# Expert-row ring of nine slots with positions counted across blocks, and the scratch arena cut from eighteen tiles to fourteen

A Trainium2 kernel in raw Bass, reviewed for correctness before it was run.

## The reference

~~~python
import math
import jax, jax.numpy as jnp
from jax import lax
import numpy as np
D_MODEL = 1024
BATCH = 1
SEQ = 1024
DEPTH = 1
ATTN_HEADS = 8
ATTN_KV_HEADS = 2
ATTN_HEAD_DIM = 64
WINDOW = 128
ATTN_BLOCK = 128
ROPE_THETA = 10000.0
DN_HEADS = 4
DN_HEAD_DIM = 128
DN_CONV = 4
DN_CHUNK = 64
ATTN_Q = ATTN_HEADS * ATTN_HEAD_DIM
ATTN_KV = ATTN_KV_HEADS * ATTN_HEAD_DIM
DN_DIM = DN_HEADS * DN_HEAD_DIM
MIX_WIDTH = ATTN_Q + DN_DIM
SPLITS = (ATTN_Q, ATTN_KV, ATTN_KV, DN_DIM, DN_DIM, DN_DIM, DN_HEADS, DN_HEADS, DN_DIM)
IN_WIDTH = ATTN_Q + 2 * ATTN_KV + 4 * DN_DIM + 2 * DN_HEADS
PEER_HEADS = 8
PEER_N_KEYS = 128
PEER_N_EXPERTS = PEER_N_KEYS * PEER_N_KEYS
PEER_QUERY_DIM = 256
PEER_TOPK = 16
PEER_TOKEN_BLOCK = 128
DEEPNORM_ALPHA = (2.0 * DEPTH) ** 0.25
DEEPNORM_BETA = (8.0 * DEPTH) ** -0.25
LN_EPS = 1e-5
RMS_EPS = 1e-6
L2_EPS = 1e-6
NEG_INF = -1e30
kernel_name = 'hymba_swa_sink_gdn_peer_deepnorm'
def layer_norm(x, g, b):
    xf = x.astype(jnp.float32)
    mu = jnp.mean(xf, axis=-1, keepdims=True)
    var = jnp.mean(jnp.square(xf - mu), axis=-1, keepdims=True)
    return ((xf - mu) * lax.rsqrt(var + LN_EPS) * g.astype(jnp.float32) + b.astype(jnp.float32)).astype(x.dtype)
def rope(x, positions):
    half = x.shape[-1] // 2
    inv_freq = ROPE_THETA ** (-jnp.arange(half, dtype=jnp.float32) / half)
    ang = positions.astype(jnp.float32)[..., None] * inv_freq
    cos = jnp.cos(ang)[:, :, None, :]
    sin = jnp.sin(ang)[:, :, None, :]
    xf = x.astype(jnp.float32)
    x1, x2 = xf[..., :half], xf[..., half:]
    return jnp.concatenate([x1 * cos - x2 * sin, x2 * cos + x1 * sin], axis=-1).astype(x.dtype)
def sliding_window_sink_attention(q, k, v, sinks):
    B, T, _, hd = q.shape
    L = ATTN_BLOCK
    nb = T // L
    G = ATTN_HEADS // ATTN_KV_HEADS
    qb = q.reshape(B, nb, L, ATTN_KV_HEADS, G, hd)
    def with_prev(a):
        ab = a.reshape(B, nb, L, ATTN_KV_HEADS, hd)
        prev = jnp.pad(ab[:, :-1], ((0, 0), (1, 0), (0, 0), (0, 0), (0, 0)))
        return jnp.concatenate([prev, ab], axis=2)
    kb, vb = with_prev(k), with_prev(v)
    s = jnp.einsum('bnqhgd,bnkhd->bnhgqk', qb, kb, preferred_element_type=jnp.float32) * (hd ** -0.5)
    blk = jnp.arange(nb)[:, None] * L
    qpos = blk + jnp.arange(L)[None, :]
    kpos = blk - L + jnp.arange(2 * L)[None, :]
    delta = qpos[:, :, None] - kpos[:, None, :]
    allowed = (delta >= 0) & (delta < WINDOW) & (kpos[:, None, :] >= 0)
    s = jnp.where(allowed[None, :, None, None], s, NEG_INF)
    sink_col = jnp.broadcast_to(
        sinks.astype(jnp.float32).reshape(1, 1, ATTN_KV_HEADS, G, 1, 1), s.shape[:-1] + (1,))
    p = jax.nn.softmax(jnp.concatenate([s, sink_col], axis=-1), axis=-1)[..., :-1]
    o = jnp.einsum('bnhgqk,bnkhd->bnqhgd', p.astype(v.dtype), vb)
    return o.reshape(B, T, ATTN_HEADS * hd)
def causal_short_conv(x, w):
    K, C = w.shape
    y = lax.conv_general_dilated(
        x, w[:, None, :].astype(x.dtype), window_strides=(1,), padding=[(K - 1, 0)],
        dimension_numbers=('NWC', 'WIO', 'NWC'), feature_group_count=C)
    return jax.nn.silu(y)
def gated_delta_rule(q, k, v, g, beta):
    B, H, T, dk = q.shape
    dv = v.shape[-1]
    C = DN_CHUNK
    N = T // C
    q = q * (dk ** -0.5)
    q, k, v = (a.reshape(B, H, N, C, a.shape[-1]) for a in (q, k, v))
    g, beta = (a.reshape(B, H, N, C) for a in (g, beta))
    gc = jnp.cumsum(g, axis=-1)
    causal = jnp.tril(jnp.ones((C, C), dtype=bool))
    strict = jnp.tril(jnp.ones((C, C), dtype=bool), -1)
    diff = gc[..., :, None] - gc[..., None, :]
    decay = jnp.where(causal, jnp.exp(jnp.where(causal, diff, 0.0)), 0.0)
    k_beta = k * beta[..., None]
    a_mat = jnp.where(strict, jnp.einsum('bhnid,bhnjd->bhnij', k_beta, k) * decay, 0.0)
    eye = jnp.eye(C, dtype=q.dtype)
    rhs = jnp.concatenate([v * beta[..., None], k_beta * jnp.exp(gc)[..., None]], axis=-1)
    sol = lax.linalg.triangular_solve(eye + a_mat, rhs, left_side=True, lower=True, unit_diagonal=True)
    u, w = sol[..., :dv], sol[..., dv:]
    qk = jnp.einsum('bhnid,bhnjd->bhnij', q, k) * decay
    q_dec = q * jnp.exp(gc)[..., None]
    k_dec = k * jnp.exp(gc[..., -1:] - gc)[..., None]
    g_last = jnp.exp(gc[..., -1])
    def step(S, xs):
        qk_i, qd_i, kd_i, u_i, w_i, gl_i = xs
        v_new = u_i - jnp.einsum('bhid,bhde->bhie', w_i, S)
        o_i = jnp.einsum('bhid,bhde->bhie', qd_i, S) + jnp.einsum('bhij,bhje->bhie', qk_i, v_new)
        S = S * gl_i[..., None, None] + jnp.einsum('bhid,bhie->bhde', kd_i, v_new)
        return S, o_i
    xs = tuple(jnp.moveaxis(a, 2, 0) for a in (qk, q_dec, k_dec, u, w, g_last))
    S0 = jnp.zeros((B, H, dk, dv), q.dtype)
    _, o = lax.scan(step, S0, xs)
    return jnp.moveaxis(o, 0, 2).reshape(B, H, T, dv)
def l2_normalize(a):
    return a * lax.rsqrt(jnp.sum(jnp.square(a), axis=-1, keepdims=True) + L2_EPS)
def hybrid_mixer(x, positions, w_in, attn_sinks, conv_w, a_log, dt_bias, dn_norm_g, w_out):
    B, T, _ = x.shape
    proj = x @ w_in
    offsets = np.cumsum(SPLITS)[:-1].tolist()
    q_a, k_a, v_a, q_d, k_d, v_d, b_d, a_d, z_d = jnp.split(proj, offsets, axis=-1)
    q_a = rope(q_a.reshape(B, T, ATTN_HEADS, ATTN_HEAD_DIM), positions)
    k_a = rope(k_a.reshape(B, T, ATTN_KV_HEADS, ATTN_HEAD_DIM), positions)
    v_a = v_a.reshape(B, T, ATTN_KV_HEADS, ATTN_HEAD_DIM)
    o_attn = sliding_window_sink_attention(q_a, k_a, v_a, attn_sinks)
    qkv = causal_short_conv(jnp.concatenate([q_d, k_d, v_d], axis=-1), conv_w).astype(jnp.float32)
    q_d, k_d, v_d = jnp.split(qkv, 3, axis=-1)
    to_heads = lambda a: jnp.transpose(a.reshape(B, T, DN_HEADS, DN_HEAD_DIM), (0, 2, 1, 3))
    q_d, k_d, v_d = l2_normalize(to_heads(q_d)), l2_normalize(to_heads(k_d)), to_heads(v_d)
    beta = jnp.transpose(jax.nn.sigmoid(b_d.astype(jnp.float32)), (0, 2, 1))
    g = -jnp.exp(a_log.astype(jnp.float32)) * jax.nn.softplus(
        a_d.astype(jnp.float32) + dt_bias.astype(jnp.float32))
    g = jnp.transpose(g, (0, 2, 1))
    o_dn = jnp.transpose(gated_delta_rule(q_d, k_d, v_d, g, beta), (0, 2, 1, 3))
    o_dn = o_dn * lax.rsqrt(jnp.mean(jnp.square(o_dn), axis=-1, keepdims=True) + RMS_EPS)
    o_dn = o_dn * dn_norm_g.astype(jnp.float32) * jax.nn.silu(
        z_d.reshape(B, T, DN_HEADS, DN_HEAD_DIM).astype(jnp.float32))
    o_dn = o_dn.reshape(B, T, DN_DIM).astype(x.dtype)
    return jnp.concatenate([o_attn, o_dn], axis=-1) @ w_out
def peer_ffn(x, w_query, sub_keys, expert_u, expert_v):
    B, T, D = x.shape
    L = PEER_TOKEN_BLOCK
    K = PEER_TOPK
    xt = x.reshape(-1, L, D)
    def one_block(xb):
        q = (xb @ w_query).reshape(L, PEER_HEADS, 2, PEER_QUERY_DIM // 2)
        s = jnp.einsum('lhpd,hpkd->lhpk', q, sub_keys, preferred_element_type=jnp.float32)
        vals, idx = lax.top_k(s, K)
        cand = (vals[..., 0, :, None] + vals[..., 1, None, :]).reshape(L, PEER_HEADS, K * K)
        cidx = (idx[..., 0, :, None] * PEER_N_KEYS + idx[..., 1, None, :]).reshape(L, PEER_HEADS, K * K)
        best, pos = lax.top_k(cand, K)
        expert = jnp.take_along_axis(cidx, pos, axis=-1)
        gate = jax.nn.softmax(best, axis=-1)
        u = expert_u[expert]
        v = expert_v[expert]
        h = jax.nn.gelu(jnp.einsum('ld,lhkd->lhk', xb, u), approximate=False)
        return jnp.einsum('lhk,lhkd->ld', (h * gate).astype(xb.dtype), v)
    return lax.map(one_block, xt).reshape(B, T, D)
def setup_inputs(seed: int = 0) -> dict:
    key = jax.random.key(seed)
    ks = jax.random.split(key, 20)
    f32 = jnp.float32
    nrm = lambda k, shape, std: jax.random.normal(k, shape, f32) * std
    x = nrm(ks[0], (BATCH, SEQ, D_MODEL), 1.0)
    positions = jnp.broadcast_to(jnp.arange(SEQ, dtype=jnp.int32)[None, :], (BATCH, SEQ))
    w_in = nrm(ks[1], (D_MODEL, IN_WIDTH), D_MODEL ** -0.5)
    attn_sinks = nrm(ks[2], (ATTN_HEADS,), 0.5)
    conv_w = nrm(ks[3], (DN_CONV, 3 * DN_DIM), DN_CONV ** -0.5)
    a_log = jnp.log(jax.random.uniform(ks[4], (DN_HEADS,), f32, 1.0, 16.0))
    dt = jnp.exp(jax.random.uniform(ks[5], (DN_HEADS,), f32, math.log(1e-3), math.log(1e-1)))
    dt_bias = dt + jnp.log(-jnp.expm1(-dt))
    dn_norm_g = 1.0 + nrm(ks[6], (DN_HEAD_DIM,), 0.02)
    w_out = nrm(ks[7], (MIX_WIDTH, D_MODEL), MIX_WIDTH ** -0.5 * DEEPNORM_BETA)
    ln1_g = 1.0 + nrm(ks[8], (D_MODEL,), 0.02)
    ln1_b = nrm(ks[9], (D_MODEL,), 0.02)
    peer_w_query = nrm(ks[10], (D_MODEL, PEER_HEADS * PEER_QUERY_DIM), D_MODEL ** -0.5)
    peer_sub_keys = nrm(ks[11], (PEER_HEADS, 2, PEER_N_KEYS, PEER_QUERY_DIM // 2), (PEER_QUERY_DIM // 2) ** -0.5)
    peer_u = nrm(ks[12], (PEER_N_EXPERTS, D_MODEL), D_MODEL ** -0.5)
    peer_v = nrm(ks[13], (PEER_N_EXPERTS, D_MODEL), DEEPNORM_BETA)
    ln2_g = 1.0 + nrm(ks[14], (D_MODEL,), 0.02)
    ln2_b = nrm(ks[15], (D_MODEL,), 0.02)
    return {'x': x, 'positions': positions, 'w_in': w_in, 'attn_sinks': attn_sinks,
            'conv_w': conv_w, 'a_log': a_log, 'dt_bias': dt_bias, 'dn_norm_g': dn_norm_g,
            'w_out': w_out, 'ln1_g': ln1_g, 'ln1_b': ln1_b, 'peer_w_query': peer_w_query,
            'peer_sub_keys': peer_sub_keys, 'peer_u': peer_u, 'peer_v': peer_v,
            'ln2_g': ln2_g, 'ln2_b': ln2_b}
def reference(x, positions, w_in, attn_sinks, conv_w, a_log, dt_bias, dn_norm_g, w_out,
              ln1_g, ln1_b, peer_w_query, peer_sub_keys, peer_u, peer_v, ln2_g, ln2_b):
    h = x
    for _ in range(DEPTH):
        mix = hybrid_mixer(h, positions, w_in, attn_sinks, conv_w, a_log, dt_bias, dn_norm_g, w_out)
        h = layer_norm(DEEPNORM_ALPHA * h + mix, ln1_g, ln1_b)
        ffn = peer_ffn(h, peer_w_query, peer_sub_keys, peer_u, peer_v)
        h = layer_norm(DEEPNORM_ALPHA * h + ffn, ln2_g, ln2_b)
    return h
_drawn_inputs = setup_inputs
def setup_inputs(seed=0):
    import zlib
    import numpy as np
    out = dict(_drawn_inputs(seed))
    spreads = {}
    factors = {'attn_sinks': 8.0, 'dn_norm_g': 3.142, 'ln2_g': 2.875, 'ln2_b': 2.865}
    for name, (base, spread) in spreads.items():
        noise = np.random.default_rng([zlib.crc32(name.encode()), seed]).standard_normal(out[name].shape)
        drawn = base * np.exp(spread * noise) if base else spread * noise
        out[name] = __import__('jax').numpy.asarray(drawn.astype(out[name].dtype))
    for name, factor in factors.items():
        out[name] = (out[name] * factor).astype(out[name].dtype)
    return out
~~~

## The kernel before

This version passed the check below.

Parts that the change does not touch are left out, as marked.

~~~python
import math
from contextlib import ExitStack
import numpy as np
import concourse.bass as bass
from concourse import mybir
from concourse.alu_op_type import AluOpType as ALU
ACT = mybir.ActivationFunctionType
AX = mybir.AxisListType
F32, I32, U32 = mybir.dt.float32, mybir.dt.int32, mybir.dt.uint32
P = 128
SEQ, D = 1024, 1024
NB = SEQ // P
KT = D // P
HEADS, KV, HD = 8, 2, 64
GROUP = HEADS // KV
HALF = HD // 2
DH, DK = 4, 128
CHUNK = 64
TAPS = 4
PH, KEYS, TOPK = 8, 128, 16
LISTS = 2 * PH
SLOTS = PH * TOPK
ALPHA = 2.0 ** 0.25
LN_EPS, RMS_EPS, L2_EPS = 1e-5, 1e-6, 1e-6
NEG = -1e30
LOWEST = -3e38
W = 256
IN_CHUNKS = (HEADS * HD + 2 * KV * HD + 4 * DH * DK) // W
OUT_CHUNKS = D // W
Q_CHUNKS = LISTS * P // W
CHUNKS = IN_CHUNKS + OUT_CHUNKS + Q_CHUNKS
RING = 8
PAIRS = SLOTS // 2
SPAN = P // 2
PART = SLOTS // 4
DIAGS = 4
KEPT = (IN_CHUNKS + OUT_CHUNKS + 2, IN_CHUNKS + OUT_CHUNKS + 5)
STREAMED = [c for c in range(CHUNKS) if c not in KEPT]
EARLY = 2 + RING * 2 * D // (KT * W)
KINDS = {"att": (0, 1), "rest": (2,), "conv0": (3, 4), "conv1": (5, 6), "conv2": (7, 8), "z": (9, 10)}
CONV_KINDS, FLAT_KINDS = ("conv0", "conv1", "conv2"), ("att", "rest", "z")
PASS_BANKS = ((5, 3), (4, 0), (1, 2))
# ... lines 43 to 48 left out
HALF_USED, LOAD_OF, LOADS, COPIED, LAST_COPY = {}, {}, [], {}, []
# ... lines 50 to 74 left out
TWO_PI = (6.28125, 2029.0 / 2 ** 20, 2 * math.pi - 6.28125 - 2029.0 / 2 ** 20)
CONSTS = {}
# ... lines 77 to 83 left out
CONST_COLS = _at
# ... lines 85 to 104 left out
EARLIER = dict(
# ... lines 106 to 110 left out
NEXT_IN = ("more1", "sel1", "rest1", "pick1", "top2", "more2", "sel2", "rest2", "pick2", "top3", "more3")
AFTER_IN = ("sel3", "rest3", "pick3")
FRONT = ("rope", "gates", "taps1", "scores", "taps2", "softmax", "turn_p", "att_o", "norms", "decay")
OWN = {name: 1 for name in ("top1",) + NEXT_IN + AFTER_IN}
assert sum(EARLIER.values()) + sum(OWN.values()) == PAIRS and 2 * sum(OWN.values()) <= PART
class Marks:
    def __init__(self, earlier=None, own=None, behind={}):
        self.names, self.behind = list(EARLIER) + list(OWN), behind
        self.earlier, self.own, self.done = earlier, own, sum(OWN.values())
# ... lines 120 to 129 left out
class Signal:
    def __init__(self, sem, per_block, before):
        self.sem, self.per_block, self.before = sem, per_block, before
    def at(self, n, k):
        assert k + self.before > 0
        return self.sem, n * self.per_block + (k + self.before)
def build(nc, io):
    ctx = ExitStack()
    with ctx:
        def sb(name, cols, dt=F32, parts=P):
            return ctx.enter_context(nc.sbuf_tensor(name, [parts, cols], dt))
        def sem(name):
            return ctx.enter_context(nc.semaphore(name))
        def signal(name, per_block=1, before=0):
            return Signal(sem(name), per_block, before)
        bank = [ctx.enter_context(nc.psum_tensor(f"bank{i}", [P, 512], F32)) for i in range(6)]
        expert_sum = [ctx.enter_context(nc.psum_tensor(f"expert_sum{i}", [P, 512], F32)) for i in range(2)]
        const = sb("const", CONST_COLS)
        C = {k: const[:, a:b] for k, (a, b) in CONSTS.items()}
# ... lines 149 to 161 left out
        LN_ROWS = slice(HD, HD + 8)
# ... lines 163 to 171 left out
        xT_even = sb("xT_even", D)
        o_cat = sb("o_cat", D)
        oT = sb("oT", KT * P)
        xT = [xT_even, o_cat]
        x1 = sb("x1", D)
        x_pair = sb("x_pair", 2 * D)
        gate_used = sb("gate_used", SLOTS)
        expert_used = sb("expert_used", SLOTS, U32)
        small = sb("small", 216)
        tiles = 18
        arena = sb("arena", tiles * 512)
        gate = sb("gate", SLOTS)
        h_raw = sb("h_raw", SLOTS)
        diag = sb("diag", DIAGS * SPAN)
        def tile(i, k=1):
            return arena[:, i * 512:(i + k) * 512] if i < tiles else conv[:, (i - tiles) * 512:(i - tiles + k) * 512]
        def by_head(ap, h=DH):
            return ap.rearrange("p (h c) -> p h c", h=h)
        def col(i, k=1):
            return small[:, i:i + k]
        def over_cols(ap, k):
            return ap.unsqueeze(2).to_broadcast([P, ap.shape[1], k])
        def over_heads(ap, h):
            return ap.unsqueeze(1).to_broadcast([P, h, ap.shape[1]])
        S_BETA, S_EB, S_AX, S_NX, S_MN, S_SP, S_G, S_GC, S_GL, S_EGC, S_BG, S_KD = (4 * i for i in range(12))
        S_MAX, S_NMAX, S_SUM, S_SNK, S_DEN, S_RIN = (48 + 8 * i for i in range(6))
        S_SS, S_VE, S_LN, S_R, S_T = (96 + 4 * i for i in range(5))
        S_LN1, S_OUT = 120, 200
        S_GM, S_GS, S_GR = 160, 168, 176
        S_RT = 184
# ... lines 202 to 247 left out
        nT_ready = signal("nT_ready", 1)
        x0_ready = signal("x0_ready", 1)
        sq = signal("sq", 5)
        sq_copied = signal("sq_copied", 5)
        prod = signal("prod", 3)
        prod_added = signal("prod_added", 3)
        turn = signal("turn", 4)
        turn_copied = signal("turn_copied", 4)
        merge = signal("merge", 2)
        merged = signal("merged", 2)
        scaled = signal("scaled", 5)
        solved = signal("solved", 2)
        solved_copied = signal("solved_copied", 2)
        w_state = signal("w_state", 2)
        v_new = signal("v_new", 2)
        o_done = signal("o_done", 2)
        kv_done = signal("kv_done", 2)
        state_new = signal("state_new", 2, before=1)
        o_copied = signal("o_copied", 2)
# ... lines 267 to 280 left out
        x1_T = signal("x1_T", 2)
        x1_Tc = signal("x1_Tc", 2)
        queries_c = signal("queries_c", 4)
        key_scores = signal("key_scores", 4)
        key_scores_c = signal("key_scores_c", 4, before=1)
        best_sub = signal("best_sub", 2)
        best_exp = signal("best_exp", 2)
        gates_out = signal("gates_out", 2)
        late_gates = signal("late_gates", 1)
        gathered = [signal(f"gathered{i}", 16 * len(range(i, SLOTS, RING))) for i in range(RING)]
        dotted = signal("dotted", SLOTS)
        gelued = signal("gelued", PAIRS)
        weighted = signal("weighted", SLOTS)
        rows_staged = signal("rows_staged", 1, before=1)
        diag_ready = signal("diag_ready", SLOTS)
        added = signal("added", SLOTS, before=RING)
        sums_read = signal("sums_read", 1, before=1)
        out_ready = signal("out_ready", 1, before=1)
        staged = signal("staged", 4)
        stored = signal("stored", 16, before=32)
        DVE_STEPS, ACT_STEPS, LN_STEPS = 94, 6, 7
        dve_done = signal("dve_done", DVE_STEPS)
        act_done = signal("act_done", ACT_STEPS)
        dve_out_done = signal("dve_out_done", LN_STEPS)
        act_out_done = signal("act_out_done", 1)
        LN1_G, LN1_B = (bank[0], bank[1]), (bank[5], bank[2])
        LN2_G, LN2_B = (bank[0], bank[1]), (bank[2], bank[4])
        conv3 = [c[:, :].rearrange("p (t c) -> p t c", t=3 * DH) for c in conv_in]
        convo = conv[:, :].rearrange("p (t c) -> p t c", t=3 * DH)
        keysT = k_keys[0:HD, :].rearrange("p (g c) -> p g c", g=KV)
        vrows = v_rows[:, :].rearrange("p (s c) -> p s c", s=2)
        ring3 = ring[:, :].rearrange("p (r c) -> p r c", r=RING)
        A_ROT, A_T = 16, 10
        A_QT = 8
        A_P, A_PT = 0, 4
        A_ATT = 2
        def att_of(m):
            return att_odd[:, :] if m % 2 and m > 1 else arena[:, A_ATT * 512:(A_ATT + 2) * 512]
        def z_of(m):
            return z_odd[:, :] if m % 2 and m > 1 else z[:, :]
        A_SQ = 12
        (A_UG, A_EG, A_DD, A_DI, A_DT, A_A, A_NT, A_E32, A_E64, A_R, A_N2, A_N2T, A_N4,
         A_KBG, A_KDEC, A_VB, A_QKT, A_QDT) = range(tiles)
        A_N4T, A_N8 = tiles + 1, tiles + 2
        A_Z, A_TT, A_U, A_WT, A_VN = A_N2, A_N2T, A_N4, A_N4T, A_N8
        A_N, A_O = A_UG, A_DD
        A_QP, A_S, A_CAND, A_HOT, A_BEST = 0, 4, 8, 12, 14
        best = [arena[:, (A_BEST * 512 + i * LISTS * TOPK):(A_BEST * 512 + (i + 1) * LISTS * TOPK)] for i in range(3)]
        best_v, best_i, best_if = best[0], best[1].bitcast(U32), best[2]
        top = [arena[:, (A_BEST + 2) * 512 + i * SLOTS:(A_BEST + 2) * 512 + (i + 1) * SLOTS] for i in range(6)]
        top_v, top_p, pos_hi, pos_lo, pos_u, pos_v = top[0], top[1].bitcast(U32), top[2], top[3], top[4].bitcast(U32), top[5].bitcast(U32)
        rot = arena[:, A_ROT * 512:A_ROT * 512 + 640].rearrange("p (h c) -> p h c", c=HD)
        rtmp = [arena[:, A_T * 512 + 320 * i:A_T * 512 + 320 * (i + 1)].rearrange("p (h c) -> p h c", c=HALF)
                for i in range(4)]
        positions_in = arena[:, 0:NB].bitcast(I32)
        block = ctx.enter_context(nc.Block())
        setup, late = 16 * 8, 16 * 2
        def kept_chunk(c):
            i = KEPT.index(c)
            return kept[:, i * KT * W:(i + 1) * KT * W]
        def early_place(s):
# ... lines 342 to 354 left out
        def _(sp):
            sp.sem_inc(stored.sem, 32)
            sp.dma_start(xT[0][:, :], io["xT"][0]).then_inc(xT_in[0], 16)
            sp.dma_start(early_place(0), io["weights"][0]).then_inc(early_in[0], 16)
            for dst, src in ((w_ba, io["w_ba"]), (const, io["consts"])):
                sp.dma_start(dst[:, :], src).then_inc(setup_in, 16)
            for c in range(1, CHUNKS):
                if c == IN_CHUNKS:
                    sp.dma_start(x1[:, :], io["x"][0]).then_inc(x_loaded.sem, 16)
                if c in KEPT:
                    sp.dma_start(kept_chunk(c), io["weights"][c]).then_inc(kept_in[KEPT.index(c)], 16)
                    continue
                s = STREAMED.index(c)
                if s >= EARLY:
                    sp.wait_ge(*used(STREAMED[s - EARLY], 0))
                sp.dma_start(early_place(s), io["weights"][c]).then_inc(early_in[s % EARLY], 16)
            def load(g):
                c, _, half = LOADS[g]
# ... lines 373 to 377 left out
                alone(sp)
                sp.dma_start(half_place(g), io["weights"][c][:, half * KT * W // 2:(half + 1) * KT * W // 2]).then_inc(half_in[g % 4], 16)
            def load_xT(m):
                alone(sp)
                sp.dma_start(xT[m % 2][:, :], io["xT"][bass.ds(m, 1), :, :].rearrange("n p c -> (n p) c")).then_inc(xT_in[m % 2], 16)
            for n in range(NB - 1):
                sp.wait_ge(*o_T.at(n, 2))
# ... lines 385 to 392 left out
                alone(sp)
                sp.dma_start(x1[:, :], io["x"][bass.ds(n + 1, 1), :, :].rearrange("n p c -> (n p) c")).then_inc(x_loaded.sem, 16)
                for half in range(2):
                    for c in range(IN_CHUNKS, IN_CHUNKS + OUT_CHUNKS):
                        load(LOAD_OF[c, n + 1, half])
                for c in range(IN_CHUNKS + OUT_CHUNKS, CHUNKS):
                    if c not in KEPT:
                        for half in range(2):
                            load(LOAD_OF[c, n + 1, half])
            sp.wait_ge(*stored.at(NB, 0))
        def ring_free(j):
            before = j - RING if j >= RING else (SLOTS - 1 - (SLOTS - 1 - j) % RING) - SLOTS
            return before + 1
        def arrived(j):
            return 16 * (j // RING + 1)
        @block.gpsimd
        def _(pool):
            def gathers(n, first=0):
                for j in range(first, SLOTS):
                    if j % PART == 0:
                        pool.wait_ge(*staged.at(n, 1 + j // PART))
                        alone(pool)
                    pool.wait_ge(*added.at(n, ring_free(j)))
                    gather(j)
            def gather(j):
                alone(pool)
                pool.indirect_dma_start(
                    out=ring[:, (j % RING) * 2 * D:(j % RING + 1) * 2 * D], out_offset=None, in_=io["uv"],
                    in_offset=bass.IndirectOffsetOnAxis(ap=expert_used[:, j:j + 1], axis=0),
                ).then_inc(gathered[j % RING].sem, 16)
            pool.wait_ge(*staged.at(0, 1))
            for j in range(RING):
                pool.wait_ge(*used(max(c for s, c in enumerate(STREAMED) if s % EARLY == 2 + j), 0))
                gather(j)
            gathers(0, RING)
            for n in range(1, NB):
                gathers(n)
        @block.tensor
        def _(pe):
            ident = C["ident"]
            xTv = [t[:, :].rearrange("p (k c) -> p k c", k=KT) for t in xT]
            oTv = oT[:, :].rearrange("p (k c) -> p k c", k=KT)
            ba = w_ba[:, :].rearrange("p (k c) -> p k c", k=KT)
            sk = sub_keys[:, :].rearrange("p (l c) -> p l c", l=LISTS)
            HALVES = [range(0, KT // 2), range(KT // 2, KT)]
# ... lines 438 to 469 left out
            def channels_out(m, c, outs, act):
                for i, out in enumerate(outs):
                    for half, ks in enumerate(HALVES):
# ... lines 473 to 477 left out
                        if i == 1:
                            half_done(mm)
            def each_head(out, lhsT, rhs):
                for h in range(DH):
                    hs = slice(h * P, (h + 1) * P)
# ... lines 483 to 537 left out
            def pass_steps(n):
                def step(kind, c, m, b, t):
                    if t < 3 and KINDS[kind][0] == c:
                        if t == 0:
                            pe.wait_ge(xT_in[m % 2], 16 * (n + 1 if m % 2 else m // 2 + 1))
                        elif m == n + 1:
                            pe.wait_ge(*out_ready.at(n, 0))
# ... lines 545 to 587 left out
            def attention_turned(n, b):
                pe.wait_ge(*att_out.at(n, 1))
                turn_each(bank[b], o_cat[:, 0:512]).then_inc(o_T.sem, 1)
            def half_out(n):
                pe.wait_ge(*o_Tc.at(n, 1))
# ... lines 593 to 611 left out
            def gate_sums(n):
                pe.wait_ge(*g_ready.at(n, 2))
                pe.matmul(bank[1][:, 0:DH], C["upto"], col(S_G, DH), start=True, stop=True)
                pe.matmul(bank[1][:, DH:2 * DH], C["same64"], col(S_G, DH), start=True, stop=True).then_inc(g_sums.sem, 1)
                pe.matmul(bank[0][:, :], ones, tile(A_UG), start=True, stop=True).then_inc(g_sums.sem, 1)
            def front(n, mark):
                pe.wait_ge(in_copied, LAST_COPY[n])
# ... lines 619 to 637 left out
            def mix(n, mark, turn_over, early=False):
# ... lines 639 to 646 left out
                if not early:
                    pe.wait_ge(*half_added.at(n, 1))
                each_head(bank[5], kn, kn).then_inc(ktok.sem, 1)
                pe.wait_ge(*o_Tc.at(n, 1))
                turn_each(bank[4], vn).then_inc(ktok.sem, 1)
                each_head(bank[2], kn, qn).then_inc(ktok.sem, 1)
                mark("kk")
                spare(early, 2)
                pe.wait_ge(*a_ready.at(n, 1))
                pe.wait_ge(*decays.at(n, 2))
                turn_each(bank[0], tile(A_A)).then_inc(aT.sem, 1)
                mark("aT")
                spare(early, 1)
                if early:
                    pe.wait_ge(*copied("z", 0))
                pe.wait_ge(*nT_ready.at(n, 1))
                each_head(bank[1], tile(A_NT), tile(A_N)).then_inc(sq.sem, 1)
                pe.wait_ge(*scaled.at(n, 2))
                each_head(bank[3], tile(A_N), tile(A_NT)).then_inc(sq.sem, 1)
                mark("pow2")
                spare(early, 1)
                pe.wait_ge(*sq_copied.at(n, 2))
                pe.wait_ge(*scaled.at(n, 3))
                each_head(bank[4], tile(A_N2T), tile(A_N2)).then_inc(sq.sem, 1)
                each_head(bank[5], tile(A_N2), tile(A_N2T)).then_inc(sq.sem, 1)
                pe.wait_ge(*x0_ready.at(n, 1))
                each_head(bank[0], tile(A_N2), tile(A_R)).then_inc(prod.sem, 1)
                mark("pow4")
                spare(early, 1)
                pe.wait_ge(*sq_copied.at(n, 4))
                each_head(bank[1], tile(A_N4T), tile(A_N4)).then_inc(sq.sem, 1)
                pe.wait_ge(*prod_added.at(n, 1))
                each_head(bank[3], tile(A_N4), tile(A_R)).then_inc(prod.sem, 1)
                mark("pow8")
                spare(early, 1)
                pe.wait_ge(*sq_copied.at(n, 5))
                pe.wait_ge(*prod_added.at(n, 2))
                each_head(bank[4], tile(A_N8), tile(A_R)).then_inc(prod.sem, 1)
                mark("prod3")
                for m, (e, b) in enumerate(((A_E32, (5, 0, 1)), (A_E64, (3, 4, 5)))):
                    spare(early, 1)
                    if m == 0:
                        pe.wait_ge(*prod_added.at(n, 3))
                    else:
                        pe.wait_ge(*merged.at(n, 1))
                    each_head(bank[b[0]], tile(e), tile(A_R)).then_inc(turn.sem, 1)
                    turn_each(bank[b[1]], tile(A_R)).then_inc(turn.sem, 1)
                    mark(("turn32", "turn64")[m])
                    spare(early, 1)
                    pe.wait_ge(*turn_copied.at(n, 2 * m + 2))
                    each_head(bank[b[2]], tile(A_TT), tile(A_Z)).then_inc(merge.sem, 1)
                    mark(("merge32", "merge64")[m])
                pe.wait_ge(*merged.at(n, 2))
                each_head(bank[0], tile(A_R), tile(A_VB)).then_inc(solved.sem, 1)
                each_head(bank[1], tile(A_KBG), tile(A_R)).then_inc(solved.sem, 1)
                mark("solve")
                spare(early, 1)
                pe.wait_ge(*solved_copied.at(n, 2))
                pe.wait_ge(*scaled.at(n, 5))
                bw, bo, bk = 3, 2, 4
                for c in range(2):
                    rows = slice(c * CHUNK, (c + 1) * CHUNK)
                    if c == 0:
                        pe.wait_ge(*state_new.at(n, 0))
                    else:
                        spare(early, 2)
                        pe.wait_ge(*state_new.at(n, 1))
                        pe.wait_ge(*o_copied.at(n, 1))
                    each_head(bank[bw], tile(A_WT), state[:, :]).then_inc(w_state.sem, 1)
                    mark(("ws0", "ws1")[c])
                    spare(early, (2, 1)[c])
# ... lines 718 to 734 left out
                pe.wait_ge(*dn_out.at(n, 1))
                turn_each(bank[4], o_cat[:, 512:1024]).then_inc(o_T.sem, 1)
                mark("o_T")
                pe.wait_ge(*o_Tc.at(n, 2))
# ... lines 739 to 788 left out
                        step()
                    mark(name)
                for name in AFTER_IN:
                    mark(name)
            def experts(n, last):
                for q in range(taken[0], last):
                    if q == 0:
                        pe.wait_ge(*sums_read.at(n, 0))
                    for j in (2 * q, 2 * q + 1):
                        pe.wait_ge(*gathered[j % RING].at(n, arrived(j)))
                    pe.wait_ge(*diag_ready.at(n, 2 * q + 2))
                    for i in range(2):
                        for c in range(2):
                            j = 2 * q + c
                            mm = pe.matmul(expert_sum[i][c * SPAN:(c + 1) * SPAN, :],
                                           diag[:, (j % DIAGS) * SPAN:(j % DIAGS + 1) * SPAN],
                                           ring3[:, j % RING, D + i * 512:D + (i + 1) * 512],
                                           start=(q == 0), stop=(q == PAIRS - 1), tile_position=(0, c * SPAN))
                            if i == 1:
                                mm.then_inc(added.sem, 1)
                taken[0] = last
            def second_norm_rows(n):
                pe.wait_ge(*key_scores_c.at(n, 4))
                ln_row(LN2_G, 2, ln2_rows)
                ln_row(LN2_B, 3, ln2_rows)
            def turn_over(n):
# ... lines 815 to 828 left out
        def _(act):
# ... lines 830 to 834 left out
            act.sem_inc(key_scores_c.sem, 1)
            act.dma_start(positions_in, io["positions"]).then_inc(setup_in, 16)
            act.dma_start(conv_w[:, :], io["conv_w"]).then_inc(setup_in, 16)
            for dst, src in ((neg_a, "a_log"), (dt_b, "dt_bias"), (norm_g, "dn_norm_g"), (sinks, "attn_sinks")):
                act.dma_start(dst[:, :], io[src].partition_broadcast(P)).then_inc(setup_in, 16)
            act.wait_ge(setup_in, setup)
            act.activation(neg_a[:, :], neg_a[:, :], ACT.Exp).then_inc(neg_a_ready, 1)
            act.wait_ge(angles, 1)
            act.activation(sin[:, :], sin[:, :], ACT.Sin).then_inc(tables, 1)
            act.activation(cos[:, :], cos[:, :], ACT.Sin).then_inc(tables, 1)
            def first_taps(m, tiles):
                for t in tiles:
                    act.wait_ge(*copied(CONV_KINDS[t // DH], m))
                    act.wait_ge(*conv_tail.at(m, 0))
                    act.activation(convo[:, t, :], conv3[m % 2][:, t, 0:P], ACT.Copy, scale=conv_w[:, t * TAPS:t * TAPS + 1]).then_inc(tap0.sem, 1)
            def kind_out(m, kind, b):
# ... lines 851 to 857 left out
                if kind in CONV_KINDS:
                    t = CONV_KINDS.index(kind)
                    act.wait_ge(*conv_tail.at(max(m - 1, 0), 0))
                    act.copy(conv3[m % 2][:, DH * t:DH * (t + 1), TAPS - 1:TAPS - 1 + P], by_head(bank[b][:, :])).then_inc(in_copied, 1)
            def conv_out(t, b):
                kind_out(0, CONV_KINDS[t], b)
# ... lines 864 to 901 left out
            def queries_turned(n):
                act.wait_ge(*att_T.at(n, 1))
                for i in range(2):
                    act.copy(arena[0:HD, (A_QT + i) * 512:(A_QT + i + 1) * 512], bank[i][0:HD, :]).then_inc(att_Tc.sem, 1)
                act.wait_ge(*att_T.at(n, 2))
                act.wait_ge(*att_kept.at(n, 0))
                act.copy(keysT[:, :, P:2 * P], by_head(bank[2][0:HD, 0:2 * P], KV)).then_inc(att_Tc.sem, 1)
            def probabilities(n):
                act.wait_ge(*neg_max.at(n, 1))
# ... lines 911 to 1094 left out
        def _(dve):
# ... lines 1096 to 1209 left out
            def rope(n):
# ... lines 1211 to 1222 left out
                then(n, tt(rtmp[3], x_lo, sn, ALU.mult))
                tt(rot[:, :, 0:HALF], rtmp[0], rtmp[1], ALU.subtract).then_inc(roped.sem, 1)
                tt(rot[:, :, HALF:HD], rtmp[2], rtmp[3], ALU.add).then_inc(roped.sem, 1)
                dve.wait_ge(*att_kept.at(n, 0))
                dve.tensor_copy(vrows[:, 1, :], att[:, 640:768])
# ... lines 1228 to 1234 left out
            def mask_scores(n, banks):
                for i in range(4):
                    dve.wait_ge(*scored.at(n, i + 1))
                    stt(out=by_head(tile(A_P + i), 2), in0=by_head(banks[i][:, :], 2), scalar=HD ** -0.5,
                        in1=over_heads(mask[:, :], 2), op0=ALU.mult, op1=ALU.add).then_inc(masked.sem, 1)
                dve.wait_ge(*masked.at(n, 4))
                then(n, dve.tensor_reduce(col(S_MAX, HEADS), arena[:, A_P * 512:(A_P + 4) * 512].rearrange("p (h c) -> p h c", h=HEADS),
                                          AX.X, ALU.max))
                then(n, tt(col(S_MAX, HEADS), col(S_MAX, HEADS), sinks[:, :], ALU.max))
                tt(col(S_SNK, HEADS), sinks[:, :], col(S_MAX, HEADS), ALU.subtract)
                ts(col(S_NMAX, HEADS), col(S_MAX, HEADS), -1.0, None, ALU.mult).then_inc(neg_max.sem, 1)
                ts(mask[:, 0:P], mask[:, P:2 * P], -1.0, NEG, ALU.mult, ALU.add)
            def keep_tail(n):
# ... lines 1248 to 1252 left out
            def spread_gates(n):
                dve.wait_ge(*probs_T.at(n, 4))
                dve.wait_ge(*g_ready.at(n, 1))
                tt(by_head(tile(A_UG)), over_heads(C["upto"], DH), over_cols(col(S_G, DH), P), ALU.mult).then_inc(g_ready.sem, 1)
            def attention_out(n):
                dve.wait_ge(*att_o.at(n, 1))
                tt(o_cat[:, 0:512].rearrange("p (h c) -> p h c", h=HEADS), bank[4][:, :].rearrange("p (h c) -> p h c", h=HEADS),
                   over_cols(col(S_RIN, HEADS), HD), ALU.mult).then_inc(att_out.sem, 1)
            def differences(n):
                dve.wait_ge(*gc_copied.at(n, 2))
                then(n, tt(by_head(tile(A_DD)), by_head(bank[0][:, :]), over_cols(col(S_GC, DH), P), ALU.subtract))
                ts(tile(A_DI), tile(A_DD), 0.0, None, ALU.max).then_inc(diffs.sem, 1)
            def other_differences(n):
                ts(tile(A_DT), tile(A_DD), 0.0, None, ALU.min).then_inc(diffs.sem, 1)
                tt(col(S_BG, DH), col(S_BETA, DH), col(S_EGC, DH), ALU.mult)
                tt(col(S_KD, DH), col(S_GL, DH), col(S_GC, DH), ALU.subtract).then_inc(kd_pre.sem, 1)
# ... lines 1269 to 1319 left out
            def mix(n, mark, turn_over):
# ... lines 1321 to 1325 left out
                dve.wait_ge(*decays.at(n, 1))
                then(n, tt(by_head(tile(A_DI)), by_head(tile(A_DI)), over_heads(C["strict"], DH), ALU.mult))
                then(n, tt(by_head(tile(A_DI)), by_head(tile(A_DI)), over_cols(col(S_BETA, DH), P), ALU.mult))
                dve.wait_ge(*ktok.at(n, 2))
                tt(tile(A_A), bank[5][:, :], tile(A_DI), ALU.mult).then_inc(a_ready.sem, 1)
                dve.wait_ge(*a_ready.at(n, 1))
                tt(by_head(tile(A_N)), by_head(tile(A_A)), over_heads(C["same16"], DH), ALU.mult)
                dve.wait_ge(*kd_exp.at(n, 1))
                dve.wait_ge(*ktok.at(n, 1))
                tt(by_head(tile(A_KBG)), by_head(bank[3][:, :]), over_cols(col(S_BG, DH), P), ALU.mult).then_inc(scaled.sem, 1)
                tt(by_head(tile(A_KDEC)), by_head(bank[3][:, :]), over_cols(col(S_KD, DH), P), ALU.mult).then_inc(scaled.sem, 1)
                mark("kk")
                dve.wait_ge(*aT.at(n, 1))
                tt(by_head(tile(A_NT)), by_head(bank[0][:, :]), over_heads(C["same16"], DH), ALU.mult).then_inc(nT_ready.sem, 1)
                dve.wait_ge(*nT_ready.at(n, 1))
                stt(out=by_head(tile(A_R)), in0=by_head(tile(A_NT)), scalar=-1.0, in1=over_heads(C["ident"], DH),
                    op0=ALU.mult, op1=ALU.add).then_inc(x0_ready.sem, 1)
                dve.wait_ge(*ktok.at(n, 3))
                tt(by_head(tile(A_VB)), by_head(bank[4][:, :]), over_cols(col(S_BETA, DH), P), ALU.mult).then_inc(scaled.sem, 1)
                mark("aT")
                tt(by_head(tile(A_E32)), by_head(tile(A_A)), over_heads(C["off32"], DH), ALU.mult)
                tt(by_head(tile(A_E64)), by_head(tile(A_A)), over_heads(C["off64"], DH), ALU.mult)
                dve.wait_ge(*decays.at(n, 2))
                then(n, tt(by_head(tile(A_DT)), by_head(tile(A_DT)), over_heads(C["upto"], DH), ALU.mult))
                mark("pow2")
                dve.wait_ge(*prod.at(n, 1))
                tt(tile(A_R), tile(A_R), bank[0][:, :], ALU.add).then_inc(prod_added.sem, 1)
                dve.wait_ge(*ktok.at(n, 4))
                tt(tile(A_QKT), bank[2][:, :], tile(A_DT), ALU.mult).then_inc(scaled.sem, 1)
                tt(tile(A_QDT), conv[:, 0:512], tile(A_EG), ALU.mult).then_inc(scaled.sem, 1)
                mark("pow4")
                for k, b, name in ((1, 3, "pow8"), (2, 4, "prod3")):
                    dve.wait_ge(*prod.at(n, k + 1))
                    dve.wait_ge(*prod_added.at(n, k))
                    tt(tile(A_R), tile(A_R), bank[b][:, :], ALU.add).then_inc(prod_added.sem, 1)
                    mark(name)
                for m, b in enumerate((1, 5)):
                    mark(("turn32", "turn64")[m])
                    dve.wait_ge(*merge.at(n, m + 1))
                    tt(tile(A_R), tile(A_R), bank[b][:, :], ALU.subtract).then_inc(merged.sem, 1)
                    mark(("merge32", "merge64")[m])
                mark("solve")
# ... lines 1368 to 1387 left out
                then(n, dve.tensor_reduce(col(S_SS, DH), by_head(tile(A_DI)), AX.X, ALU.add))
                ts(col(S_SS, DH), col(S_SS, DH), 1.0 / DK, None, ALU.mult).then_inc(o_ms.sem, 1)
                then(n, tt(by_head(tile(A_O)), by_head(tile(A_O)), over_heads(norm_g[:, :], DH), ALU.mult))
                dve.wait_ge(*silu_done.at(n, 1))
                then(n, tt(tile(A_O), tile(A_O), z_of(n), ALU.mult))
                dve.wait_ge(*root.at(n, 1))
                refine(lambda ins: then(n, ins), col(S_RT, DH), col(S_SS, DH), RMS_EPS, col(S_RT + 4, DH))
                tt(by_head(o_cat[:, 512:1024]), by_head(tile(A_O)), over_cols(col(S_RT, DH), P), ALU.mult).then_inc(dn_out.sem, 1)
                mark("dn")
                mark("o_T")
# ... lines 1398 to 1415 left out
                mark("qu0")
                for i in range(4):
                    dve.wait_ge(*key_scores_c.at(n, i + 1))
                    then(n, sixteen_best(n, best_v, best_i, [arena[:, A_S * 512 + l * KEYS:A_S * 512 + (l + 1) * KEYS] for l in range(4 * i, 4 * i + 4)], 4 * i,
                                         lambda: mark(f"top{i}")))
                    keys_of = slice(4 * i * TOPK, 4 * (i + 1) * TOPK)
                    dve.tensor_copy(best_if[:, keys_of], best_i[:, keys_of])
                    mark(f"more{i}")
                    pair = (2 * i, 2 * i + 1)
                    cands = [arena[:, A_CAND * 512 + h * 256:A_CAND * 512 + (h + 1) * 256] for h in pair]
                    for h, cd in zip(pair, cands):
                        ins = tt(cd.rearrange("p (a b) -> p a b", a=TOPK), bv[:, h, 0, :].unsqueeze(2).to_broadcast([P, TOPK, TOPK]),
                                 bv[:, h, 1, :].unsqueeze(1).to_broadcast([P, TOPK, TOPK]), ALU.add)
                    then(n, ins)
                    then(n, sixteen_best(n, top_v, top_p, cands, 2 * i, lambda: mark(f"sel{i}")))
                    if i in (0, 3):
                        hs = slice(0, 2) if i == 0 else slice(2, PH)
                        tt(gt[:, hs], tv[:, hs], tv[:, hs, 0:1].to_broadcast([P, hs.stop - hs.start, TOPK]), ALU.subtract).then_inc(best_sub.sem, 1)
                    mark(f"rest{i}")
                    two = slice(2 * i * TOPK, 2 * (i + 1) * TOPK)
# ... lines 1436 to 1457 left out
                weights_out(n, 2, slice(2, PH))
                by_pair(gate_used, gate, PART, SLOTS).then_inc(late_gates.sem, 1)
            def weights_out(n, part, hs):
                dve.wait_ge(*best_exp.at(n, part))
                then(n, dve.tensor_reduce(col(S_GS + hs.start, hs.stop - hs.start), gt[:, hs], AX.X, ALU.add))
                then(n, dve.reciprocal(col(S_GR + hs.start, hs.stop - hs.start), col(S_GS + hs.start, hs.stop - hs.start)))
                tt(gt[:, hs], gt[:, hs], over_cols(col(S_GR + hs.start, hs.stop - hs.start), TOPK), ALU.mult).then_inc(gates_out.sem, 1)
                dve.wait_ge(*gates_out.at(n, part))
            def by_pair(dst, src, first, last):
# ... lines 1467 to 1475 left out
                for s in range(2):
                    for c in range(2):
                        ins = dve.tensor_copy(x_pair[s * SPAN:(s + 1) * SPAN, c * D:(c + 1) * D], x1[c * SPAN:(c + 1) * SPAN, :])
                ins.then_inc(rows_staged.sem, 1)
            def experts(n, first, last):
                if first == 0:
                    dve.wait_ge(*rows_staged.at(n, 1))
                for q in range(first, last):
                    for j in (2 * q, 2 * q + 1):
                        dve.wait_ge(*gathered[j % RING].at(n, arrived(j)))
                        u = ring3[:, j % RING, 0:D]
                        dve.tensor_tensor_reduce(u, u, x_pair[:, (j % 2) * D:(j % 2 + 1) * D], 1.0, 0.0, ALU.mult, ALU.add, h_raw[:, j:j + 1]).then_inc(dotted.sem, 1)
            out_steps = [0]
            def then_out(n):
                def wait_for(ins):
                    out_steps[0] += 1
                    ins.then_inc(dve_out_done.sem, 1)
                    dve.wait_ge(*dve_out_done.at(n, out_steps[0]))
                return wait_for
            def read_sums(n):
                dve.wait_ge(*added.at(n, SLOTS))
                for i in range(2):
                    for c in range(2):
# ... lines 1499 to 1508 left out
            def second_shift(n):
                norm_shift(oT, LN2_B, ln2_rows.at(n, 2)).then_inc(out_ready.sem, 1)
            def turn_over(n):
                dve.wait_ge(*used(CHUNKS - 1, n))
# ... lines 1513 to 1523 left out
            experts(NB - 1, sum(OWN.values()), PAIRS)
            dve.wait_ge(*stored.at(NB - 1, 0))
            read_sums(NB - 1)
            dve.wait_ge(*sums_read.at(NB - 1, 1))
# ... lines 1528 to 1535 left out
def kernel(**inputs):
# ... lines 1537 to 1560 left out
    io = {k: nc.dram_tensor(f"in_{k}", v.shape, mybir.dt.from_np(v.dtype), kind="ExternalInput").ap() for k, v in arrays.items()}
    io["out"] = nc.dram_tensor("out_0", (NB, P, D), F32, kind="ExternalOutput").ap()
# ... lines 1563 to 1566 left out
~~~

## The change

The change deepens the ring of gathered expert rows from eight slots to nine, so one more gather can be in flight. Nine does not divide the 128 slots of a block, so ring places and arrival counts now follow the running index `n * SLOTS + j`. The space comes from the arena, which loses four tiles. The two off-diagonal masks move onto tiles whose contents are dead, `vb` and `kbg` go into the idle halves of `o_cat` and `oT`, and the candidate and top-k scratch is packed tighter.

~~~diff
--- before.py
+++ after.py
@@ -28,9 +28,9 @@
 IN_CHUNKS = (HEADS * HD + 2 * KV * HD + 4 * DH * DK) // W
 OUT_CHUNKS = D // W
 Q_CHUNKS = LISTS * P // W
 CHUNKS = IN_CHUNKS + OUT_CHUNKS + Q_CHUNKS
-RING = 8
+RING = 9
 PAIRS = SLOTS // 2
 SPAN = P // 2
 PART = SLOTS // 4
 DIAGS = 4
@@ -177,9 +177,9 @@
         x_pair = sb("x_pair", 2 * D)
         gate_used = sb("gate_used", SLOTS)
         expert_used = sb("expert_used", SLOTS, U32)
         small = sb("small", 216)
-        tiles = 18
+        tiles = 14
         arena = sb("arena", tiles * 512)
         gate = sb("gate", SLOTS)
         h_raw = sb("h_raw", SLOTS)
         diag = sb("diag", DIAGS * SPAN)
@@ -253,8 +253,9 @@
         prod_added = signal("prod_added", 3)
         turn = signal("turn", 4)
         turn_copied = signal("turn_copied", 4)
         merge = signal("merge", 2)
+        blocks_off = signal("blocks_off", 1)
         merged = signal("merged", 2)
         scaled = signal("scaled", 5)
         solved = signal("solved", 2)
         solved_copied = signal("solved_copied", 2)
@@ -286,9 +287,9 @@
         best_sub = signal("best_sub", 2)
         best_exp = signal("best_exp", 2)
         gates_out = signal("gates_out", 2)
         late_gates = signal("late_gates", 1)
-        gathered = [signal(f"gathered{i}", 16 * len(range(i, SLOTS, RING))) for i in range(RING)]
+        gathered = [sem(f"gathered{i}") for i in range(RING)]
         dotted = signal("dotted", SLOTS)
         gelued = signal("gelued", PAIRS)
         weighted = signal("weighted", SLOTS)
         rows_staged = signal("rows_staged", 1, before=1)
@@ -308,29 +309,34 @@
         conv3 = [c[:, :].rearrange("p (t c) -> p t c", t=3 * DH) for c in conv_in]
         convo = conv[:, :].rearrange("p (t c) -> p t c", t=3 * DH)
         keysT = k_keys[0:HD, :].rearrange("p (g c) -> p g c", g=KV)
         vrows = v_rows[:, :].rearrange("p (s c) -> p s c", s=2)
-        ring3 = ring[:, :].rearrange("p (r c) -> p r c", r=RING)
-        A_ROT, A_T = 16, 10
+        def place(n, j):
+            r = (n * SLOTS + j) % RING
+            return ring[:, r * 2 * D:(r + 1) * 2 * D]
+        def arrived(n, j):
+            return gathered[(n * SLOTS + j) % RING], 16 * ((n * SLOTS + j) // RING + 1)
+        A_T = 10
         A_QT = 8
         A_P, A_PT = 0, 4
         A_ATT = 2
         def att_of(m):
             return att_odd[:, :] if m % 2 and m > 1 else arena[:, A_ATT * 512:(A_ATT + 2) * 512]
         def z_of(m):
             return z_odd[:, :] if m % 2 and m > 1 else z[:, :]
         A_SQ = 12
-        (A_UG, A_EG, A_DD, A_DI, A_DT, A_A, A_NT, A_E32, A_E64, A_R, A_N2, A_N2T, A_N4,
-         A_KBG, A_KDEC, A_VB, A_QKT, A_QDT) = range(tiles)
+        A_UG, A_EG, A_DD, A_DI, A_DT, A_A, A_NT, A_R, A_N2, A_N2T, A_N4, A_KDEC, A_QKT, A_QDT = range(tiles)
+        A_E32, A_E64 = A_UG, A_NT
+        vb, kbg = o_cat[:, 512:1024], oT[:, 512:1024]
         A_N4T, A_N8 = tiles + 1, tiles + 2
         A_Z, A_TT, A_U, A_WT, A_VN = A_N2, A_N2T, A_N4, A_N4T, A_N8
         A_N, A_O = A_UG, A_DD
-        A_QP, A_S, A_CAND, A_HOT, A_BEST = 0, 4, 8, 12, 14
+        A_QP, A_S, A_CAND, A_HOT, A_BEST = 0, 4, 8, 9, 11
         best = [arena[:, (A_BEST * 512 + i * LISTS * TOPK):(A_BEST * 512 + (i + 1) * LISTS * TOPK)] for i in range(3)]
         best_v, best_i, best_if = best[0], best[1].bitcast(U32), best[2]
-        top = [arena[:, (A_BEST + 2) * 512 + i * SLOTS:(A_BEST + 2) * 512 + (i + 1) * SLOTS] for i in range(6)]
+        top = [arena[:, A_BEST * 512 + 3 * LISTS * TOPK + i * SLOTS:A_BEST * 512 + 3 * LISTS * TOPK + (i + 1) * SLOTS] for i in range(6)]
         top_v, top_p, pos_hi, pos_lo, pos_u, pos_v = top[0], top[1].bitcast(U32), top[2], top[3], top[4].bitcast(U32), top[5].bitcast(U32)
-        rot = arena[:, A_ROT * 512:A_ROT * 512 + 640].rearrange("p (h c) -> p h c", c=HD)
+        rot = arena[:, A_T * 512 + 1280:A_T * 512 + 1920].rearrange("p (h c) -> p h c", c=HD)
         rtmp = [arena[:, A_T * 512 + 320 * i:A_T * 512 + 320 * (i + 1)].rearrange("p (h c) -> p h c", c=HALF)
                 for i in range(4)]
         positions_in = arena[:, 0:NB].bitcast(I32)
         block = ctx.enter_context(nc.Block())
@@ -399,32 +405,27 @@
                     if c not in KEPT:
                         for half in range(2):
                             load(LOAD_OF[c, n + 1, half])
             sp.wait_ge(*stored.at(NB, 0))
-        def ring_free(j):
-            before = j - RING if j >= RING else (SLOTS - 1 - (SLOTS - 1 - j) % RING) - SLOTS
-            return before + 1
-        def arrived(j):
-            return 16 * (j // RING + 1)
         @block.gpsimd
         def _(pool):
             def gathers(n, first=0):
                 for j in range(first, SLOTS):
                     if j % PART == 0:
                         pool.wait_ge(*staged.at(n, 1 + j // PART))
                         alone(pool)
-                    pool.wait_ge(*added.at(n, ring_free(j)))
-                    gather(j)
-            def gather(j):
+                    pool.wait_ge(*added.at(n, j - RING + 1))
+                    gather(n, j)
+            def gather(n, j):
                 alone(pool)
                 pool.indirect_dma_start(
-                    out=ring[:, (j % RING) * 2 * D:(j % RING + 1) * 2 * D], out_offset=None, in_=io["uv"],
+                    out=place(n, j), out_offset=None, in_=io["uv"],
                     in_offset=bass.IndirectOffsetOnAxis(ap=expert_used[:, j:j + 1], axis=0),
-                ).then_inc(gathered[j % RING].sem, 16)
+                ).then_inc(arrived(n, j)[0], 16)
             pool.wait_ge(*staged.at(0, 1))
             for j in range(RING):
                 pool.wait_ge(*used(max(c for s, c in enumerate(STREAMED) if s % EARLY == 2 + j), 0))
-                gather(j)
+                gather(0, j)
             gathers(0, RING)
             for n in range(1, NB):
                 gathers(n)
         @block.tensor
@@ -686,8 +687,9 @@
                 for m, (e, b) in enumerate(((A_E32, (5, 0, 1)), (A_E64, (3, 4, 5)))):
                     spare(early, 1)
                     if m == 0:
                         pe.wait_ge(*prod_added.at(n, 3))
+                        pe.wait_ge(*blocks_off.at(n, 1))
                     else:
                         pe.wait_ge(*merged.at(n, 1))
                     each_head(bank[b[0]], tile(e), tile(A_R)).then_inc(turn.sem, 1)
                     turn_each(bank[b[1]], tile(A_R)).then_inc(turn.sem, 1)
@@ -696,10 +698,10 @@
                     pe.wait_ge(*turn_copied.at(n, 2 * m + 2))
                     each_head(bank[b[2]], tile(A_TT), tile(A_Z)).then_inc(merge.sem, 1)
                     mark(("merge32", "merge64")[m])
                 pe.wait_ge(*merged.at(n, 2))
-                each_head(bank[0], tile(A_R), tile(A_VB)).then_inc(solved.sem, 1)
-                each_head(bank[1], tile(A_KBG), tile(A_R)).then_inc(solved.sem, 1)
+                each_head(bank[0], tile(A_R), vb).then_inc(solved.sem, 1)
+                each_head(bank[1], kbg, tile(A_R)).then_inc(solved.sem, 1)
                 mark("solve")
                 spare(early, 1)
                 pe.wait_ge(*solved_copied.at(n, 2))
                 pe.wait_ge(*scaled.at(n, 5))
@@ -794,16 +796,16 @@
                 for q in range(taken[0], last):
                     if q == 0:
                         pe.wait_ge(*sums_read.at(n, 0))
                     for j in (2 * q, 2 * q + 1):
-                        pe.wait_ge(*gathered[j % RING].at(n, arrived(j)))
+                        pe.wait_ge(*arrived(n, j))
                     pe.wait_ge(*diag_ready.at(n, 2 * q + 2))
                     for i in range(2):
                         for c in range(2):
                             j = 2 * q + c
                             mm = pe.matmul(expert_sum[i][c * SPAN:(c + 1) * SPAN, :],
                                            diag[:, (j % DIAGS) * SPAN:(j % DIAGS + 1) * SPAN],
-                                           ring3[:, j % RING, D + i * 512:D + (i + 1) * 512],
+                                           place(n, j)[:, D + i * 512:D + (i + 1) * 512],
                                            start=(q == 0), stop=(q == PAIRS - 1), tile_position=(0, c * SPAN))
                             if i == 1:
                                 mm.then_inc(added.sem, 1)
                 taken[0] = last
@@ -1331,29 +1333,30 @@
                 dve.wait_ge(*a_ready.at(n, 1))
                 tt(by_head(tile(A_N)), by_head(tile(A_A)), over_heads(C["same16"], DH), ALU.mult)
                 dve.wait_ge(*kd_exp.at(n, 1))
                 dve.wait_ge(*ktok.at(n, 1))
-                tt(by_head(tile(A_KBG)), by_head(bank[3][:, :]), over_cols(col(S_BG, DH), P), ALU.mult).then_inc(scaled.sem, 1)
+                dve.wait_ge(*stored.at(n, -16))
+                tt(by_head(kbg), by_head(bank[3][:, :]), over_cols(col(S_BG, DH), P), ALU.mult).then_inc(scaled.sem, 1)
                 tt(by_head(tile(A_KDEC)), by_head(bank[3][:, :]), over_cols(col(S_KD, DH), P), ALU.mult).then_inc(scaled.sem, 1)
                 mark("kk")
                 dve.wait_ge(*aT.at(n, 1))
                 tt(by_head(tile(A_NT)), by_head(bank[0][:, :]), over_heads(C["same16"], DH), ALU.mult).then_inc(nT_ready.sem, 1)
                 dve.wait_ge(*nT_ready.at(n, 1))
                 stt(out=by_head(tile(A_R)), in0=by_head(tile(A_NT)), scalar=-1.0, in1=over_heads(C["ident"], DH),
                     op0=ALU.mult, op1=ALU.add).then_inc(x0_ready.sem, 1)
                 dve.wait_ge(*ktok.at(n, 3))
-                tt(by_head(tile(A_VB)), by_head(bank[4][:, :]), over_cols(col(S_BETA, DH), P), ALU.mult).then_inc(scaled.sem, 1)
+                tt(by_head(vb), by_head(bank[4][:, :]), over_cols(col(S_BETA, DH), P), ALU.mult).then_inc(scaled.sem, 1)
                 mark("aT")
-                tt(by_head(tile(A_E32)), by_head(tile(A_A)), over_heads(C["off32"], DH), ALU.mult)
-                tt(by_head(tile(A_E64)), by_head(tile(A_A)), over_heads(C["off64"], DH), ALU.mult)
                 dve.wait_ge(*decays.at(n, 2))
                 then(n, tt(by_head(tile(A_DT)), by_head(tile(A_DT)), over_heads(C["upto"], DH), ALU.mult))
                 mark("pow2")
                 dve.wait_ge(*prod.at(n, 1))
                 tt(tile(A_R), tile(A_R), bank[0][:, :], ALU.add).then_inc(prod_added.sem, 1)
                 dve.wait_ge(*ktok.at(n, 4))
                 tt(tile(A_QKT), bank[2][:, :], tile(A_DT), ALU.mult).then_inc(scaled.sem, 1)
                 tt(tile(A_QDT), conv[:, 0:512], tile(A_EG), ALU.mult).then_inc(scaled.sem, 1)
+                tt(by_head(tile(A_E32)), by_head(tile(A_A)), over_heads(C["off32"], DH), ALU.mult)
+                tt(by_head(tile(A_E64)), by_head(tile(A_A)), over_heads(C["off64"], DH), ALU.mult).then_inc(blocks_off.sem, 1)
                 mark("pow4")
                 for k, b, name in ((1, 3, "pow8"), (2, 4, "prod3")):
                     dve.wait_ge(*prod.at(n, k + 1))
                     dve.wait_ge(*prod_added.at(n, k))
@@ -1421,9 +1424,9 @@
                     keys_of = slice(4 * i * TOPK, 4 * (i + 1) * TOPK)
                     dve.tensor_copy(best_if[:, keys_of], best_i[:, keys_of])
                     mark(f"more{i}")
                     pair = (2 * i, 2 * i + 1)
-                    cands = [arena[:, A_CAND * 512 + h * 256:A_CAND * 512 + (h + 1) * 256] for h in pair]
+                    cands = [arena[:, A_CAND * 512 + h % 2 * 256:A_CAND * 512 + (h % 2 + 1) * 256] for h in pair]
                     for h, cd in zip(pair, cands):
                         ins = tt(cd.rearrange("p (a b) -> p a b", a=TOPK), bv[:, h, 0, :].unsqueeze(2).to_broadcast([P, TOPK, TOPK]),
                                  bv[:, h, 1, :].unsqueeze(1).to_broadcast([P, TOPK, TOPK]), ALU.add)
                     then(n, ins)
@@ -1481,10 +1484,10 @@
                 if first == 0:
                     dve.wait_ge(*rows_staged.at(n, 1))
                 for q in range(first, last):
                     for j in (2 * q, 2 * q + 1):
-                        dve.wait_ge(*gathered[j % RING].at(n, arrived(j)))
-                        u = ring3[:, j % RING, 0:D]
+                        dve.wait_ge(*arrived(n, j))
+                        u = place(n, j)[:, 0:D]
                         dve.tensor_tensor_reduce(u, u, x_pair[:, (j % 2) * D:(j % 2 + 1) * D], 1.0, 0.0, ALU.mult, ALU.add, h_raw[:, j:j + 1]).then_inc(dotted.sem, 1)
             out_steps = [0]
             def then_out(n):
                 def wait_for(ins):
~~~

## The check

The check is the build for the chip, then a run in the instruction-level simulator with its race detector on. The run must end, and the outputs must be finite and agree with the reference within bounds. The ways it can end:

A. it passes
B. a data race: two accesses to the same memory (SBUF, PSUM or DRAM) that nothing orders, a PSUM bank conflict among them
C. a semaphore race: a wait that different increments can meet, or an increment or clear that is not ordered with a wait and can change what the wait sees
D. deadlock or hang: instructions wait on each other for ever, whether the build finds the cycle, the simulator stops, or the run times out
E. NaN or inf turns up in an output or on the way
F. wrong values: finite, but they differ from the reference by more than the check allows
G. a read of memory that was never written or still holds another tile's data, or an access out of bounds
H. the build refuses the kernel: no space, an operand or instruction that the hardware rules do not allow, or a check of the builder such as low-precision accumulation
I. the chip stops the program with an error

## The review, before the run

**Space.** One more ring slot costs 2·1024 fp32, or 8 KiB per partition. Four arena tiles of 512 fp32 return exactly 8 KiB.

**Ring counts.** Let g = 128n + j. `arrived` gives slot g % 9 the value 16·(g//9 + 1), and `gather` increments that same semaphore.
- The pool waits for `added.at(n, j - RING + 1)`, which is 128n + j + 1. With the initial 9 that means g − 8 finished additions, so row g − 9 has been added.
- At n=1, j=0 the value is 129, which is 120 additions, so row 119 is free. The smallest k is −8, and −8 + 9 passes the assertion in `at`.
- An addition follows `diag_ready`, and therefore the in-place dot product on the same slot.
- For its ring slots, pair q needs only additions up to row 2q − 8, so the ring itself closes no cycle.

**Start-up.** `EARLY` becomes 11. The 21 streamed chunks put s=2..10 and 13..20 in the ring, and slot 8 holds only s=10. The pool's `max(...)` covers each slot. Weight places 0 and 1 now end with s=11 and 12. The code that first reuses them is not shown, but the neighbouring code is written in terms of `EARLY`.

**E32 over A_N, E64 over A_NT.** The tensor engine reads N and NT only in the first two squarings. The vector engine now writes E32 and E64 after `dve.wait_ge(*prod.at(n, 1))`, which the tensor engine issues after those squarings. `A_A` stays intact in tile 5. `blocks_off` rises once per block and is awaited before `turn32`. It also covers E64 for `turn64`.

**kbg in oT[:, 512:1024].** The earlier contents are the stored output and the transposed operands.
- `stored.at(n, -16)` is 16n + 16. With 32 at the start this means n − 1 stores, up to block n−2.
- Block n−1's output reaches `oT` only in the tail of block n, after `used(CHUNKS - 1, n)`.
- For n=0 and n=1 the initial 32 satisfies the wait, and no output has yet been stored from `oT`.
- The solve reads `kbg` before the second transposed half arrives.

**vb in o_cat[:, 512:1024].** This buffer is also the odd `xT`.
- The sync queue reloads it only after `o_T.at(n, 2)`. The tensor engine waits on `xT_in` and reads it in the passes before the next block's `ktok`.
- The `vb` write waits for `ktok.at(n, 3)`. The attention half uses columns 0:512.
- The normalised output overwrites `vb` after waits on tensor-engine work that follows the solve.

**Tile renumbering.** N2, N2T and N4 are tiles 8 to 10. KDEC is 11, QKT 12 and QDT 13. `A_Z`, `A_TT` and `A_U` keep their old relation to them. `tiles + 1` and `tiles + 2` still map to the same parts of `conv`.

**Top-k scratch.** CAND is tile 8 and HOT is tiles 9–10. BEST covers columns 5632–6400 and `top` covers 6400–7168, the exact end of the arena. Reusing CAND per pair stays on the vector engine, with `then` waits between pairs.

**rot.** It now sits at 6400–7040. It still overlaps `top`, as before, and newly overlaps `A_SQ` (6144–7168). The squares need the finished convolution taps. The scalar engine's `queries_turned` already waits for both `att_T` increments, so squares issued after it follow the transposes' reads.

**Counts and numerics.** `scaled` still rises five times. No `then` call was added or removed, so 94 steps stand. The arithmetic is the same. The new vector operands start at partition 0, so the Trainium skill's "VectorE: DVE Perf Modes" hazard for inputs starting in different quadrants does not arise.

**Least trust.** The `rot`/`A_SQ` overlap deserves the least trust, together with any unseen use of tiles 14–17. `tile` would silently send a use of tiles 14–16 into `conv`. The visible ordering and the complete set of renamed constants argue against both.

Chances: A 0.73, B 0.11, C 0.01, D 0.04, E 0.01, F 0.04, G 0.02, H 0.03, I 0.01.

Forecast: A

## The result

The version passed the check. It also gave the right result on a Trainium2 chip.

## Why

The run passed with the race detector on, and a Trainium2 run gave the right result. No earlier try and no run with a part left out is shown. The points below come from the code, and each slip named is not run.

**Ring places.** Nine does not divide 128, so the slot now follows the running row g = 128n + j. In `place` and `arrived` both sides use `(n * SLOTS + j) % RING`, so writer and readers agree on the slot.
- The pool waits `added.at(n, j - RING + 1)`, which is 128n + j + 1. With the initial 9 this demands g − 8 additions, so row g − 9, the last user of the slot, has been added.
- For n=1, j=0 that is 129, or 120 additions. Row 119 is finished and slot 128 % 9 = 2 is free.
- A place left at `j % RING` beside the new wait would have been a race: row 128 would enter slot 0, which holds row 126, after only 120 additions.

**Arrival counts.** Each slot has its own semaphore, and row g waits for 16·(g//9 + 1). A slot's next gather starts only after its previous row was added, which itself follows that row's arrival. Two gathers are therefore never in flight on one semaphore.

**E32 and E64 on the tiles of N and NT.** In tensor-engine order come the two squarings that read `tile(A_N)` and `tile(A_NT)`, then later the matmul that raises `prod`. The vector engine writes E32 and E64 after `dve.wait_ge(*prod.at(n, 1))`, so the squarings are over. Left in their old place before that wait, the same writes would have hit N and NT while the squarings could still read them.

On the reading side, `pe.wait_ge(*blocks_off.at(n, 1))` stands before `turn32`. The two writes also precede the second and third `prod_added` increments in vector-engine order. Whether that alone would have sufficed is not settled.

**kbg in `oT`.** The output of block n − 2 may still be leaving `oT` when block n starts. `dve.wait_ge(*stored.at(n, -16))` waits for 16n + 16, which is 32 plus n − 1 stores. No other wait printed here puts the write after that store; code that is not printed may do so, so whether leaving the line out would race is not settled. The sum 16n + 32 would instead ask for block n − 1's store, which by the visible structure comes later, so it would risk a hang.

**vb in `o_cat`.** The solve reads `vb` before the tensor engine turns `o_cat[:, 512:1024]` and raises `o_T` a second time. The sync queue waits `o_T.at(n, 2)` before it goes on to refill that buffer.

**Readiness of both.** `kbg` is the first `scaled` increment and `vb` the third. The tensor engine waits for `scaled.at(n, 2)` and `scaled.at(n, 3)` long before the solve. The total stays five.

**Arena.** The ring grows by 2048 fp32 columns and the arena shrinks by 4·512 = 2048. `best` covers 5632–6400 and `top` covers 6400–7168, the last column. CAND shrinks to one tile because `h % 2` reuses it per pair, on one engine and with `then` waits.

Among the new overlaps are `rot` with `A_SQ`, `best` with `rtmp`, and HOT with another part of `rtmp` than before. The writers of the squares, the uses of HOT and the body of `sixteen_best` are not printed, so for these the passing run is the evidence, not the code.

## On a chip

The chip run gave the right result, but it shows only the DMA and engine timings that occurred in it. The skill page "DMA: Bandwidth & Descriptors" says that two DMAs in flight on one semaphore can satisfy a wait early; the ring keeps clear of this with one semaphore per slot and a refill only after the addition.

## The review in hindsight

The forecast was right. The deciding step was the ring count worked with numbers: "At n=1, j=0 the value is 129, which is 120 additions, so row 119 is free." It closed one of the places where a ring length that does not divide the block could have failed. The `prod` order for E32 and E64 and the count behind `stored.at(n, -16)` closed the next two.

There is a real gap in the overlap list. The review names `rot` against `A_SQ` but not the other new overlaps of the rope and top-k scratch. `best` at 5632–6400 now lies on `rtmp` at 5120–6400, where before it did not, and it runs past the start of `A_SQ` at 6144. HOT at 4608–5632 now meets `rtmp` at 5120–5632, where before, starting at 6144, it met only the end of it. The printed offsets show this. It did no harm in the run, and the visible uses of `best` and `rtmp` are on the vector engine.

The review also did not quote the `scaled.at(n, 2)` and `scaled.at(n, 3)` waits that make `kbg` and `vb` ready for the solve. It checked only that the total stays five.

## What to carry to other kernels

When a ring's length stops dividing the work per block, check that slot, free-wait and arrival count all use the same running index, and work out the first row of the second block with numbers. When buffers are moved onto dead ones, find for each the last read of the old contents and the wait that puts the new write after it; a write may have to move later in its engine's stream. List every overlap the new offsets create, not only the ones that the change names. Keep one completion semaphore per DMA slot in flight, as the Trainium skill's DMA page advises.
